# A change to a kernel

A Trainium2 kernel in raw Bass for eight cores. Each change is traced through the code before it is run; then its result is given, and at the end why.

## The inputs

From the reference program:

~~~python
D_MODEL = 1024
BATCH = 8
SEQ = 2048
DEPTH = 4
DEC_BATCH = 32
DEC_SEQ = 64
PAST_LEN = 1024
CHUNK = 64
HEAD_DIM = 64
N_HEADS = 8
KV_HEADS = 2
GROUP = N_HEADS // KV_HEADS
WINDOW = 128
WIN_CHUNKS = WINDOW // CHUNK
ATTN_WIDTH = N_HEADS * HEAD_DIM
KV_WIDTH = KV_HEADS * HEAD_DIM
CONV_DIM = 256
CONV_W = 3
MEM_HEADS = 4
MEM_WIDTH = MEM_HEADS * HEAD_DIM
N_MEM = 256
MIX_WIDTH = ATTN_WIDTH + CONV_DIM + MEM_WIDTH
SPLIT_IDX = [ATTN_WIDTH, ATTN_WIDTH + KV_WIDTH, ATTN_WIDTH + 2 * KV_WIDTH,
             ATTN_WIDTH + 2 * KV_WIDTH + CONV_DIM, ATTN_WIDTH + 2 * KV_WIDTH + 2 * CONV_DIM,
             ATTN_WIDTH + 2 * KV_WIDTH + 3 * CONV_DIM]
IN_WIDTH = ATTN_WIDTH + 2 * KV_WIDTH + 3 * CONV_DIM + MEM_WIDTH
D_FF = ((8 * D_MODEL // 3 + 255) // 256) * 256
EPS = 1e-6
ATTN_SCALE = HEAD_DIM ** -0.5
NEG = -1e30
kernel_name = "hymba_swa_sink_shortconv_memxattn_stream"
def setup_inputs(seed: int = 0) -> dict:
    key = jax.random.key(seed)
    ks = jax.random.split(key, 24)
    f32 = jnp.float32
    nrm = lambda k, shape, scale: jax.random.normal(k, shape, f32) * scale
    gain = lambda k, shape: 1.0 + 0.05 * jax.random.normal(k, shape, f32)
    win_rows = min(WINDOW, PAST_LEN)
    return {
        "x_prompt": nrm(ks[0], (BATCH, SEQ, D_MODEL), 1.0),
        "x_sample": nrm(ks[1], (DEC_BATCH, DEC_SEQ, D_MODEL), 1.0),
        "mem_prompt": nrm(ks[2], (BATCH, N_MEM, D_MODEL), 1.0),
        "cache_win_k": nrm(ks[3], (DEPTH, DEC_BATCH, win_rows, KV_HEADS, HEAD_DIM), 1.0),
        "cache_win_v": nrm(ks[4], (DEPTH, DEC_BATCH, win_rows, KV_HEADS, HEAD_DIM), 1.0),
        "cache_conv": nrm(ks[5], (DEPTH, DEC_BATCH, CONV_W - 1, CONV_DIM), 1.0),
        "cache_mem_k": nrm(ks[6], (DEPTH, DEC_BATCH, N_MEM, MEM_HEADS, HEAD_DIM), 1.0),
        "cache_mem_v": nrm(ks[7], (DEPTH, DEC_BATCH, N_MEM, MEM_HEADS, HEAD_DIM), 1.0),
        "attn_norm_g": gain(ks[8], (DEPTH, D_MODEL)),
        "w_in": nrm(ks[9], (DEPTH, D_MODEL, IN_WIDTH), D_MODEL ** -0.5),
        "q_norm_g": gain(ks[10], (DEPTH, HEAD_DIM)),
        "k_norm_g": gain(ks[11], (DEPTH, HEAD_DIM)),
        "sinks": nrm(ks[12], (DEPTH, N_HEADS), 0.5),
        "conv_w": nrm(ks[13], (DEPTH, CONV_W, CONV_DIM), CONV_W ** -0.5),
        "mem_norm_g": gain(ks[14], (DEPTH, D_MODEL)),
        "w_mem_kv": nrm(ks[15], (DEPTH, D_MODEL, 2 * MEM_WIDTH), D_MODEL ** -0.5),
        "mq_norm_g": gain(ks[16], (DEPTH, HEAD_DIM)),
        "mk_norm_g": gain(ks[17], (DEPTH, HEAD_DIM)),
        "out_norm_g": gain(ks[18], (DEPTH, MIX_WIDTH)),
        "w_out": nrm(ks[19], (DEPTH, MIX_WIDTH, D_MODEL), MIX_WIDTH ** -0.5),
        "ffn_norm_g": gain(ks[20], (DEPTH, D_MODEL)),
        "w_gate_up": nrm(ks[21], (DEPTH, D_MODEL, 2 * D_FF), D_MODEL ** -0.5),
        "w_down": nrm(ks[22], (DEPTH, D_FF, D_MODEL), D_FF ** -0.5),
    }
~~~

## The kernel

This version passes the check below. Parts that the changes do not touch are left out, as marked.

~~~python
import numpy as np
from contextlib import ExitStack
import concourse.bass as bass
import concourse.mybir as mybir
from concourse.bass_utils import run_bass_kernel_spmd
F32 = mybir.dt.float32
BF16 = mybir.dt.bfloat16
AF = mybir.ActivationFunctionType
ALU = mybir.AluOpType
DEPTH = 4
D = 1024
NCORES = 8
NG = 4
T = 576
TP = 512
# ... lines 16 to 21 left out
ORDER = [(2 * h + i, l) for h in range(2) for l in range(DEPTH) for i in range(2)]
NS = len(ORDER)
LAST = NS - 1
XBUF = [[0, 1, 2, 3], [4, 5, 6, 7], [8, 9, 0, 1], [2, 3, 4, 5]]
ITEMS = ["w0", "m0", "w1", "w2", "w3", "ws", "m1", "ms"]
NI = len(ITEMS)
BEFORE = [next((t for t in range(s) if ORDER[t] == (ORDER[s][0] - 1, ORDER[s][1])), -1) for s in range(NS)]
# ... lines 29 to 43 left out
    def mark(self, *key):
        self.n += self.by
        self.value[key] = self.n
        return self.sem, self.by
    def at(self, *key):
        return self.sem, self.value.get(key, 0)
# ... lines 50 to 52 left out
    def wait_ge(self, sem, value):
        if self.e is not None and self.seen.get(sem.name, 0) < value:
            self.seen[sem.name] = value
            self.e.wait_ge(sem, value)
class Nothing:
    def then_inc(self, sem, by):
        return self
    def wait_ge(self, sem, value):
        return self
    def matmul(self, *a, **k):
        return self
    def activation(self, **k):
        return self
    def tensor_tensor(self, **k):
        return self
# ... lines 68 to 73 left out
    def memset(self, *a):
        return self
# ... lines 76 to 79 left out
def build_program():
    nc = bass.Bass("TRN2", target_bir_lowering=False)
    L = DEPTH
# ... lines 83 to 86 left out
    xT_in = din("xT", [NG, 4, 128, 2 * T])
# ... lines 88 to 96 left out
    yT = dout("yT", [NG, 4, 128, 2 * T])
# ... lines 98 to 118 left out
    with ExitStack() as es:
        def sb(name, shape, dt):
            return es.enter_context(nc.sbuf_tensor(name, shape, dt))
        def signal(name, by=1):
            return Signal(es.enter_context(nc.semaphore(name)), by)
        xp = [sb("x%d" % i, [128, 2, T], F32) for i in range(10)]
        xa = sb("xa", [128, 8, T], BF16)
        mx = sb("mx", [128, 8, T], BF16)
        uq = sb("uq", [128, 8, T], BF16)
        kf = sb("kf", [128, T], F32)
        kh = sb("kh", [128, T], BF16)
# ... lines 130 to 133 left out
        a_f = sb("a_f", [128, 4, T], F32)
        pb = sb("pb", [128, 2, T + 2], F32)
        yb = sb("yb", [128, 2, T], F32)
        psm = sb("psm", [128, 2, 4], F32)
        sq = [sb("sq%d" % i, [128, 2, T], F32) for i in range(2)]
        sqs = [sb("sqs%d" % i, [128, T], BF16) for i in range(2)]
        sqh = sb("sqh0", [128, T], BF16)
        rs = [sb("rs%d" % i, [128, T], F32) for i in range(4)]
        pT = [sb("pT%d" % i, [128, 2, 512], BF16) for i in range(4)]
        pTs = [sb("pTs%d" % i, [128, 512], BF16) for i in range(2)]
        den = [sb("den%d" % i, [128, 512], F32) for i in range(2)]
# ... lines 145 to 152 left out
        esink = sb("esink", [128, L * 4], F32)
# ... lines 154 to 158 left out
        wb = [sb("w%d" % i, [128, 2048], BF16) for i in range(NW)]
        mrstd = sb("mrstd", [128, 256], F32)
        act = sb("act", [128, NJ, T], BF16)
        xs = [xa[:].rearrange("p a t -> p (a t)").bitcast(F32)[:, 2 * T * i:2 * T * i + 2 * T].rearrange("p (a t) -> p a t", a=2)
              for i in range(2)]
        ps = [es.enter_context(nc.psum_tensor("ps%d" % i, [128, 1024], F32)) for i in range(4)]
        mm_in, mm_hn, mm_sc, mm_pv = signal("mm_in"), signal("mm_hn"), signal("mm_sc"), signal("mm_pv")
        mm_ns, mm_out, mm_up, mm_dn, mm_mem = signal("mm_ns"), signal("mm_out"), signal("mm_up"), signal("mm_dn"), signal("mm_mem")
        a_uq, a_sqh, a_ln, a_rs, a_v = signal("a_uq"), signal("a_sqh"), signal("a_ln"), signal("a_rs"), signal("a_v")
        a_sq, a_exp, a_dln, a_den, a_silu = signal("a_sq"), signal("a_exp"), signal("a_dln"), signal("a_den"), signal("a_silu")
        a_mem, a_sink, a_cb, a_lift = signal("a_mem"), signal("a_sink"), signal("a_cb"), signal("a_lift")
# ... lines 170 to 176 stand in the diff
        ld_mvc = [signal("ld_mvc%d" % i, 16) for i in range(4)]
        ld_m = [signal("ld_m%d" % i, 16) for i in range(4)]
        st_g, st_p = [signal("st_g%d" % i, 16) for i in range(4)], [signal("st_p%d" % i, 16) for i in range(2)]
        st_y, st_m, st_d = [signal("st_y%d" % i, 16) for i in range(4)], [signal("st_m%d" % i, 16) for i in range(4)], signal("st_d", 16)
# ... lines 181 to 187 stand in the diff
        def gcol(l, j, n=1):
            return gtab[:, l * GL + j: l * GL + j + n]
        def xc(g, c):
            return xp[XBUF[g][c // 2]][:, c % 2, :]
        def xpair(g, i):
            return xp[XBUF[g][i]]
        def mc(c):
            return xp[8 + c // 4][:, c // 2 % 2, 256 * (c % 2):256 * (c % 2) + 256]
        def mpair(i):
            return xp[8 + i // 2][:, i % 2, 0:512]
        def u2(u, n=H):
            return halves(ps[u][:], n)
        def vones(i, h):
            return vall[:, i, h:h + 2, :].rearrange("p b n -> p (b n)")
        def memn(l):
            if l == 0:
                return [act[:, c, 0:256] for c in range(8)]
            w = wb[place["memn", l] % NW]
            return [w[:, 256 * c:256 * c + 256] for c in range(8)]
        mst = [den[i // 2][:, 256 * (i % 2):256 * (i % 2) + 256] for i in range(4)]
        mrs = [pT[i][:].rearrange("p a b -> p (a b)").bitcast(F32)[:, 0:256] for i in range(2)]
        def x_ready(s, i):
            g, l = ORDER[s]
            return ld_x[XBUF[g][i]].at(g) if l == 0 else v_x.at("dn", s - 2, 2 * i + 1, 1)
        def place_of(k, h=None):
            item, lo = ITEMS[k], slice(0, 128) if h is None else slice(64 * h, 64 * h + 64)
            if item == "ms":
# ... lines 215 to 223 stand in the diff
                return v.rearrange("p (c t) -> p c t", c=2)
            return v if item[0] == "m" else v.rearrange("p (a t) -> p a t", a=4)
        def emptied(n):
            kind, a, *b = tiles[n]
            if kind == "in":
                return mm_in.at(a, {0: "q1", 1: "q3", 2: "v", 6: "m1", 4: "cc1", 5: "cx1", 3: "cb1"}[b[0]])
            if kind == "out":
                return mm_out.at(a, 2 * b[0] + 1, 1) if a == LAST else mm_out.at(a, 2 * b[0] + 1)
            if kind == "up":
                return mm_up.at(a, b[0], 1)
            if kind == "dn":
                return mm_dn.at(a, b[0], 1, b[1])
            return mm_mem.at(a, "k1" if b == [7] else "v1")
        def tensor_program(e):
            w = Waits(e)
            free = {}
            def tile(*key, k=8):
                n = place[key]
                width = WD.shape[-1] if key[0] == "dn" else 2048
                w.wait_ge(*ld_w[n % NW].at(n))
                return wb[n % NW][:, 0:width].rearrange("p (k n) -> p k n", k=k)
            def bank(u):
                for b in (u, (u, 0), (u, 1)):
                    if b in free:
                        for sem, value in free[b] if isinstance(free[b], list) else [free[b]]:
                            w.wait_ge(sem, value)
            def half_product(u, b, wv, co, src, si, chunk=None):
                for kc in range(8):
                    if chunk is not None:
                        w.wait_ge(*chunk(kc))
                    m = e.matmul(ps[u][:, 512 * b:512 * b + H], wv[:, kc, co:co + 128], src[:, kc, H * si:H * si + H], start=kc == 0,
# ... lines 255 to 259 left out
            def sums(u, ones, src, sem, by, first=True, last=True):
                for si in range(2):
                    m = e.matmul(ps[u][:, 512 * si:512 * si + H], ones[:], src[:, H * si:H * si + H], start=first, stop=last)
                m.then_inc(sem, by)
            def inputs(s):
                g, l = ORDER[s]
                cols = {"q0": (0, 0), "q1": (0, 128), "q2": (1, 0), "q3": (1, 128), "k": (2, 0), "v": (2, 128), "m0": (6, 0),
                        "m1": (6, 128), "cc0": (4, 0), "cc1": (4, 128), "cx0": (5, 0), "cx1": (5, 128), "cb0": (3, 0), "cb1": (3, 128)}
                for name in INPUTS:
# ... lines 269 to 285 left out
                    if name == "v":
                        for tt in range(5):
                            t0 = 128 * tt if tt < 4 else 448
                            o = ps[u][:, 128 * tt:128 * tt + 128]
# ... lines 290 to 298 left out
            def memory(l, ua, ub):
# ... lines 300 to 302 left out
                for c in range(2):
                    for kc in range(8):
                        w.wait_ge(*v_mem.at(l, "n", kc))
                        m = e.matmul(ps[ua][:, 512 * c:512 * c + 256], wv[:, kc, 128 * c:128 * c + 128], mn[kc], start=kc == 0, stop=kc == 7)
# ... lines 307 to 310 left out
                for kt in range(2):
                    for kc in range(8):
                        m = e.matmul(ps[ub][:, 512 * kt:512 * kt + 256], mn[kc][:, 128 * kt:128 * kt + 128], wv[:, kc, :], start=kc == 0,
# ... lines 314 to 317 left out
                for c in range(2):
                    w.wait_ge(*a_mem.at(l, "q%d" % c))
                    e.matmul(ps[ua][:, 512 * c:512 * c + 256], bd64[:], sqs[c][:, 0:256], start=True, stop=True).then_inc(
                        *mm_mem.mark(l, "s%d" % c))
                free[ua] = a_mem.at(l, "l1")
            def scores(s, k):
                g, l = ORDER[s]
                item = ITEMS[k]
# ... lines 326 to 331 left out
                w.wait_ge(*v_car.at(BEFORE[s]))
                if item[0] == "w" and item != "ws":
                    p = int(item[1])
                    qc = 128 * p
                    for kd in range(0 if 4 * g + p > 0 else 1, 2):
                        for h in range(2):
                            lo = slice(64 * h, 64 * h + 64)
                            if kd:
                                keys = kh[lo, qc:qc + 128]
                            elif p:
                                keys = kh[lo, qc - 128:qc]
                            else:
                                keys = kcar[l][lo, :]
                            m = e.matmul(ps[us[h]][:, 512 * kd:512 * kd + 512], keys, uq[lo, 0:4, qc:qc + 128], start=True, stop=True,
                                         tile_position=(64 * h, 0))
                elif item == "ws":
                    w.wait_ge(*ld_c["kcT"].at(s))
                    for kd in range(2):
                        for h in range(2):
                            lo = slice(64 * h, 64 * h + 64)
                            keys = kh[lo, 448:576] if kd else kcT[lo, :]
                            m = e.matmul(ps[us[h]][:, 256 * kd:256 * kd + 256], keys, uq[lo, 0:4, TP:T], start=True, stop=True,
                                         tile_position=(64 * h, 0))
                elif item == "ms":
                    w.wait_ge(*v_uq.at(s, "m1"))
                    w.wait_ge(*ld_c["mkcT"].at(s))
                    for c in range(2):
                        for kt in range(2):
                            for h in range(2):
                                lo = slice(64 * h, 64 * h + 64)
                                m = e.matmul(ps[us[h]][:, 128 * c + 64 * kt:128 * c + 64 * kt + 64], mkcT[lo, c, 128 * kt:128 * kt + 128],
                                             uq[lo, 4 + c, TP:T], start=True, stop=True, tile_position=(64 * h, 0))
                else:
                    c = int(item[1])
                    w.wait_ge(*v_uq.at(s, "m%d" % c))
                    w.wait_ge(*v_mem.at(l, "k%d" % c))
                    for kt in range(2):
                        for h in range(2):
                            lo = slice(64 * h, 64 * h + 64)
                            m = e.matmul(ps[us[h]][:, 512 * kt:512 * kt + 512], mkh[l][lo, c, 128 * kt:128 * kt + 128], uq[lo, 4 + c, 0:TP],
                                         start=True, stop=True, tile_position=(64 * h, 0))
                m.then_inc(*mm_sc.mark(s, k))
                free[us[0]] = a_exp.at(s, k, 0)
                free[us[1]] = a_exp.at(s, k, 1)
            def values(s, k):
                g, l = ORDER[s]
                item = ITEMS[k]
                u = 3
# ... lines 380 to 386 stand in the diff
                        for kd in range(2):
                            m = e.matmul(ps[u][:, 512 * h:512 * h + 256], vones(4 if kd else 9, h), pTs[h][:, 256 * kd:256 * kd + 256],
                                         start=kd == 0, stop=kd == 1)
                        m.then_inc(*mm_pv.mark(s, k, h))
                elif item == "ms":
                    for i in range(4):
                        w.wait_ge(*ld_mvc[i].at(s))
                    for h in range(2):
                        for c in range(2):
                            for kt in range(2):
                                m = e.matmul(ps[u][:, 512 * h + 64 * c:512 * h + 64 * c + 64], vones(26 + 2 * kt + c, h),
                                             pp[h][:, 0, 128 * c + 64 * kt:128 * c + 64 * kt + 64], start=kt == 0, stop=kt == 1)
                        m.then_inc(*mm_pv.mark(s, k, h))
                elif item[0] == "m":
                    c = int(item[1])
                    w.wait_ge(*v_mem.at(l, "v1"))
                    for h in range(2):
                        for kt in range(2):
                            m = e.matmul(ps[u][:, 512 * h:512 * h + 512], vones(10 + 4 * l + 2 * kt + c, h), pp[h][:, kt, :], start=kt == 0,
                                         stop=kt == 1)
                        m.then_inc(*mm_pv.mark(s, k, h))
# ... lines 408 to 419 stand in the diff
                for c in range(8):
                    for si in range(2):
                        for k in range(NJ):
                            if k % 11 == 0:
                                wv = tile("dn", s, c, k // 11, k=11)
                            if k == 0:
                                bank((0, si))
                            if c == 0 and si == 0:
                                w.wait_ge(*v_act.at(s, k))
                            m = e.matmul(ps[0][:, 512 * si:512 * si + H], wv[:, k % 11, :], act[:, k, H * si:H * si + H], start=k == 0,
                                         stop=k == NJ - 1)
# ... lines 431 to 435 left out
            def attention(s):
# ... lines 437 to 447 left out
                for k in range(NI):
                    if k + 1 < NI:
                        scores(s, k + 1)
                    values(s, k)
                    fill(FILL[2 + k])
                    if k == NI - 2:
# ... lines 454 to 457 left out
                        sums(1, ones512, sqs[0], *mm_ns.mark(s, "a1"), first=False)
# ... lines 459 to 488 left out
            def last_sums(si):
                w.wait_ge(*v_sqs.at(LAST, "h", si))
                bank((3, 1))
                e.matmul(ps[3][:, 512:512 + H], ones1024[:], sqs[0][:, H * si:H * si + H], start=True, stop=True).then_inc(
# ... lines 493 to 508 left out
            def xsums(s):
# ... lines 510 to 513 left out
                sums(1, ones1024, sqs[1], *mm_ns.mark(s, "x1"), first=False)
# ... lines 515 to 523 left out
            def tokens():
                for i in range(4):
                    w.wait_ge(*a_mem.at("t", i))
                    for j in range(2):
                        m = e.matmul(ps[1][:, 0:256], ones1024[:], sqs[i % 2][:, 256 * j:256 * j + 256], start=i + j == 0, stop=i + j == 4)
# ... lines 529 to 545 left out
        def scalar_program(e):
# ... lines 547 to 564 left out
            def head(s, name, before=None):
# ... lines 566 to 568 left out
                if name[0] != "c":
                    if before is not None:
                        w.wait_ge(*mm_hn.at(s, before))
# ... lines 572 to 576 left out
            def inputs(s):
                sums = [name[1:] for name in INPUTS if name[0] == "."]
                for n, name in enumerate(INPUTS):
# ... lines 580 to 583 left out
                    elif name[0] == ".":
                        head_norm(s, name[1:])
                    elif name == "k":
# ... lines 587 to 589 left out
                    elif name == "v":
                        u = bank_of["v"]
                        w.wait_ge(*mm_in.at(s, "v"))
                        if s:
                            w.wait_ge(*v_car.at(s - 1))
                        e.activation(out=vtok[:, 0:4], in_=ps[u][:, 0:512].rearrange("p (t h n) -> p t h n", t=4, h=2), func=AF.Copy)
                        e.activation(out=vtok[64:128, 4], in_=ps[u][64:128, 512:640].rearrange("p (t n) -> p t n", t=2),
                                     func=AF.Copy).then_inc(*a_v.mark(s))
                    elif name in ("cb0", "cb1"):
                        w.wait_ge(*mm_in.at(s, name))
                        e.activation(out=halves(a_f[:, int(name[2]), :]), in_=u2(bank_of[name]), func=AF.Copy).then_inc(*a_cb.mark(s, name))
                    elif name not in ("cx0", "cx1"):
# ... lines 602 to 604 left out
                    if n == H3 and s:
                        w.wait_ge(*v_add.at(s - 1, "h2"))
                        square(sq[0][:], xpair(ORDER[s - 1][0], 3)[:], s - 1, "h3")
                    if name == "cx1" and s == 0:
                        memory(0, 1, 2)
            def memory(l, ua, ub):
                for c in range(2):
                    w.wait_ge(*mm_mem.at(l, "k%d" % c))
                    if l:
                        w.wait_ge(*v_at.at(2 * l - 1, NI - 1))
                    e.activation(out=mst[c], in_=ps[ua][:, 512 * c:512 * c + 256], func=AF.Copy).then_inc(*a_mem.mark(l, "k%d" % c))
# ... lines 616 to 619 left out
                for kt in range(2):
                    w.wait_ge(*mm_mem.at(l, "v%d" % kt))
                    e.activation(out=mst[2 + kt], in_=ps[ub][:, 512 * kt:512 * kt + 256], func=AF.Copy).then_inc(*a_mem.mark(l, "v%d" % kt))
                for c in range(2):
                    w.wait_ge(*mm_mem.at(l, "s%d" % c))
                    e.activation(out=mrs[c], in_=ps[ua][:, 512 * c:512 * c + 256], func=AF.Ln, bias=EPS).then_inc(*a_mem.mark(l, "l%d" % c))
# ... lines 626 to 628 left out
            def exps(s, k):
                g, l = ORDER[s]
                item = ITEMS[k]
                w.wait_ge(*mm_sc.at(s, k))
                for h in range(2):
                    u, p = 1 + h, pT[2 * (k % 2) + h]
                    if item == "ws":
                        e.activation(out=pTs[h][:, 0:256], in_=ps[u][:, 0:256], func=AF.Exp, scale=0.125)
                        m = e.activation(out=pTs[h][64:128, 256:512], in_=ps[u][64:128, 256:512], func=AF.Exp, scale=0.125)
                    else:
                        if k > 1:
                            w.wait_ge(*mm_pv.at(s, k - 2, h))
                        if item == "ms":
                            m = e.activation(out=p[:, 0, 0:256], in_=ps[u][:, 0:256], func=AF.Exp, scale=0.125)
                        else:
                            k0 = 1 if k == 0 and g == 0 else 0
                            m = e.activation(out=p[:, k0:2, :], in_=u2(u, 512)[:, k0:2, :], func=AF.Exp, scale=0.125)
                    m.then_inc(*a_exp.mark(s, k, h))
            def weigh(s, k):
                item = ITEMS[k]
                n = {"ms": 128, "ws": 256}.get(item, 512)
                d = den[k % 2]
                if item[0] == "m":
                    if k > 1:
                        w.wait_ge(*v_at.at(s, k - 2))
                    for h in range(2):
                        w.wait_ge(*mm_pv.at(s, k, h))
                        m = e.activation(out=d[64 * h:64 * h + 64, 0:n], in_=ps[3][64 - 64 * h:128 - 64 * h, 512 * h:512 * h + n],
                                         func=AF.Ln)
                else:
                    for h in range(2):
                        w.wait_ge(*mm_pv.at(s, k, h))
                        m = e.activation(out=place_of(k, h), in_=raw_values(k, h), func=AF.Copy)
                    m.then_inc(*a_lift.mark(s, k))
                    w.wait_ge(*v_den.at(s, k))
                    m = e.activation(out=d[:, 0:n], in_=d[:, 0:n], func=AF.Ln)
                m.then_inc(*a_dln.mark(s, k))
                w.wait_ge(*a_dln.at(s, k))
                e.activation(out=d[:, 0:n], in_=d[:, 0:n], func=AF.Exp, scale=-1.0).then_inc(*a_den.mark(s, k))
            def xsquare(s, i):
                w.wait_ge(*x_ready(s, i))
                w.wait_ge(*mm_in.at(s - 1, "cb1"))
                if i > 1:
                    w.wait_ge(*v_add.at(s, "x%d" % (i - 1)))
                square(xs[1 if i == 0 else 0], xpair(ORDER[s][0], i)[:], s, "x%d" % i)
            def hsquare(s, i):
                w.wait_ge(*v_x.at("out", s, 2 * i + 1))
                if i == 0:
                    w.wait_ge(*v_sqs.at(s, "mem"))
                elif i == 1:
# ... lines 679 to 681 left out
                square(sq[1 if i == 0 else 0][:], xpair(ORDER[s][0], i)[:], s, "h%d" % i)
            def attention(s):
                more = s < LAST
# ... lines 685 to 690 left out
                for k in range(NI):
                    if k + 1 < NI:
                        exps(s, k + 1)
                    if k == NI - 1:
# ... lines 695 to 698 left out
                    if k == NI - 2:
                        w.wait_ge(*v_at.at(s, ITEMS.index("ws")))
                        w.wait_ge(*v_sqs.at(s, "conv"))
                        square(sq[1][:], a_f[:, 0:2, :], s, "a0")
                        w.wait_ge(*v_add.at(s - 1, "h3"))
                        square(sq[0][:], a_f[:, 2:4, :], s, "a1")
                    if SQ_FIRST:
                        weigh(s, k)
                    if k in XSQUARE and more:
                        xsquare(s + 1, XSQUARE.index(k))
                w.wait_ge(*v_at.at(s, NI - 1))
                w.wait_ge(*v_sqs.at(s, "a0"))
                square(sq[1][:], pb[:, :, 0:T], s, "mem")
                if more:
# ... lines 713 to 729 left out
            def last_norm():
# ... lines 731 to 735 left out
                for si in range(2):
                    t = slice(H * si, H * si + H)
                    for i in range(4):
                        w.wait_ge(*v_x.at("out", s, 2 * i + 1, si))
                        e.activation(out=squares4[i][:, :, t], in_=xpair(ORDER[s][0], i)[:, :, t], func=AF.Square).then_inc(
                            *a_sq.mark(s, "h%d" % i, si))
                    w.wait_ge(*mm_ns.at(s, "h", si))
                    e.activation(out=r[:, t], in_=ps[3][:, 512:512 + H], func=AF.Ln, bias=EPS).then_inc(*a_ln.mark(s, "h", si))
                    w.wait_ge(*a_ln.at(s, "h", si))
                    e.activation(out=r[:, t], in_=r[:, t], func=AF.Exp, scale=-0.5).then_inc(*a_rs.mark(s, "h", si))
            w.wait_ge(*ld_g.at())
            for l in range(L):
                m = e.activation(out=esink[:, 4 * l:4 * l + 4], in_=gcol(l, 42, 4), func=AF.Exp)
# ... lines 749 to 753 left out
            for i in range(4):
                w.wait_ge(*ld_m[i].at())
# ... lines 756 to 759 left out
            e.activation(out=mrstd[:], in_=ps[1][:, 0:256], func=AF.Ln, bias=EPS).then_inc(*a_mem.mark("tl"))
# ... lines 761 to 771 left out
        def vector_program(e):
# ... lines 773 to 778 left out
            def fold(src, o, *key):
                e.tensor_tensor(out=sqs[o][:], in0=src[:, 0, :], in1=src[:, 1, :], op=ALU.add).then_inc(*v_sqs.mark(*key))
            def gather(two, *key):
                e.tensor_tensor(out=two[1][:], in0=two[1][:], in1=two[0][:], op=ALU.add).then_inc(*v_add.mark(*key))
            def head_scale(s, name):
                l = ORDER[s][1]
# ... lines 785 to 787 left out
            def inputs(s):
                g, l = ORDER[s]
                for n, name in enumerate(INPUTS):
# ... lines 791 to 794 left out
                    elif name in ("cx0", "cx1"):
# ... lines 796 to 798 left out
                    elif name == "k":
# ... lines 800 to 804 left out
                    elif name == ".k":
                        keys(s)
                        hscale(s - 1, 6, 7)
                    elif name == "v":
                        u = bank_of["v"]
                        w.wait_ge(*a_v.at(s))
                        if g == NG - 1:
                            w.wait_ge(*st_g[3].at(s - 2))
                            e.tensor_copy(out=stg[0][:], in_=ps[u][:, 384:512]).then_inc(*v_stg.mark(s, "vp"))
                        w.wait_ge(*st_g[1].at(s - 1))
                        e.tensor_copy(out=stg[1][64:128, :], in_=ps[u][64:128, 512:640]).then_inc(*v_stg.mark(s, "v"))
                        hscale(s - 1, 2, 6)
                    elif name == "cb0":
# ... lines 818 to 828 left out
            def convolution(s, part):
                if part == 0:
                    borders(s)
                elif part < 3:
                    taps(s, part - 1)
                elif part == 3:
                    tails(s)
                else:
                    c = part - 4
                    w.wait_ge(*a_cb.at(s, "cb%d" % c))
                    w.wait_ge(*v_cnv.at(s, c, 5))
                    e.tensor_tensor(out=yb[:, c, :], in0=a_f[:, c, :], in1=yb[:, c, :], op=ALU.mult).then_inc(*v_cb.mark(s, "cb%d" % c))
            def hscale(s, c0, c1):
                if s < 0:
                    return
                g, l = ORDER[s]
# ... lines 845 to 848 left out
            def products(s, c):
                w.wait_ge(*mm_in.at(s, "cx%d" % c))
                w.wait_ge(*a_uq.at(s, "cc%d" % c))
                e.tensor_tensor(out=halves(pb[:, c, 2:2 + T]), in0=u2(bank_of["cx%d" % c]), in1=halves(uq[:, 6 + c, :]),
                                op=ALU.mult).then_inc(*v_pb.mark(s, "cx%d" % c))
            def borders(s):
                g, l = ORDER[s]
                if g == 0:
                    e.memset(pb[:, :, 0:2], 0.0)
                else:
                    w.wait_ge(*v_ptl.at(BEFORE[s], "car"))
                    e.tensor_copy(out=pb[:, :, 0:2], in_=pcar[l][:])
                w.wait_ge(*ld_cv.at())
                e.tensor_copy(out=psm[:, :, 0:2], in_=cv[:, 16 * l:16 * l + 16].rearrange("p (c s r) -> p c s r", c=2, s=4)[:, :, g, :])
                w.wait_ge(*v_pb.at(s, "cx1"))
                e.tensor_copy(out=psm[:, :, 2:4], in_=pb[:, :, 2 + TP:4 + TP]).then_inc(*v_cnv.mark(s, "psm"))
            def taps(s, c):
                l = ORDER[s][1]
                col = [gcol(l, 36 + 2 * r + c) for r in range(3)]
                w.wait_ge(*v_cnv.at(s, "psm"))
                e.tensor_scalar(out=yb[:, c, :], in0=pb[:, c, 0:T], scalar1=col[0], scalar2=None, op0=ALU.mult).then_inc(*v_cnv.mark(s, c, 0))
                for r in (1, 2):
                    w.wait_ge(*v_cnv.at(s, c, r - 1))
                    e.scalar_tensor_tensor(out=yb[:, c, :], in0=pb[:, c, r:r + T], scalar=col[r], in1=yb[:, c, :], op0=ALU.mult,
                                           op1=ALU.add).then_inc(*v_cnv.mark(s, c, r))
            def tails(s):
                g, l = ORDER[s]
                for r in range(3):
                    for c in range(2):
                        col = gcol(l, 36 + 2 * r + c)
                        w.wait_ge(*v_cnv.at(s, c, 2 + r))
                        y = yb[:, c, TP:TP + 2]
                        if r == 0:
                            m = e.tensor_scalar(out=y, in0=psm[:, c, 0:2], scalar1=col, scalar2=None, op0=ALU.mult)
                        else:
                            m = e.scalar_tensor_tensor(out=y, in0=psm[:, c, r:r + 2], scalar=col, in1=y, op0=ALU.mult, op1=ALU.add)
                        m.then_inc(*v_cnv.mark(s, c, 3 + r))
                w.wait_ge(*st_p[0].at(s - 1))
                e.tensor_copy(out=ptl[0][:], in_=pb[:, :, T:T + 2]).then_inc(*v_ptl.mark(s, 0))
                if g == NG - 1:
                    w.wait_ge(*st_p[1].at(s - 2))
                    e.tensor_copy(out=ptl[1][:], in_=pb[:, :, TP:TP + 2]).then_inc(*v_ptl.mark(s, 1))
                else:
                    e.tensor_copy(out=pcar[l][:], in_=pb[:, :, TP:TP + 2]).then_inc(*v_ptl.mark(s, "car"))
            def keys(s):
                g, l = ORDER[s]
# ... lines 895 to 897 left out
                if g == NG - 1:
                    scale(kf[:, 384:TP], kf[:, 384:TP], gcol(l, 33), r[:, 384:TP], *v_stg.mark(s, "kp"))
                scale(kf[:, TP:T], kf[:, TP:T], gcol(l, 33), r[:, TP:T], *v_stg.mark(s, "k"))
            def memory_tokens(l):
# ... lines 902 to 904 left out
                    w.wait_ge(*a_mem.at("tr"))
                for c, mn in enumerate(memn(l)):
                    scale(mn, mc(c), gcol(l, 16 + c), mrstd[:], *v_mem.mark(l, "n", c))
            def memory(l):
                for c in range(2):
                    w.wait_ge(*a_mem.at(l, "r%d" % c))
                    scale(mst[c], mst[c], gcol(l, 35), mrs[c], *v_mem.mark(l, "f%d" % c))
                for c in range(2):
                    w.wait_ge(*v_mem.at(l, "f%d" % c))
                    e.tensor_copy(out=mkh[l][:, c, :], in_=mst[c]).then_inc(*v_mem.mark(l, "k%d" % c))
                for kt in range(2):
# ... lines 916 to 929 stand in the diff
                if k < 2 and s in (0, *(t + 1 for t in MEMSTEP)):
                    for i in range(4):
                        w.wait_ge(*st_m[i].at(MEMSTEP[s - 1] if s else 0))
# ... lines 933 to 941 stand in the diff
                    w.wait_ge(*mm_pv.at(s, k, h))
                    m = e.tensor_copy(out=place_of(k, h), in_=raw_values(k, h))
                m.then_inc(*v_lift.mark(s, k))
            def divide(s, k):
                item = ITEMS[k]
                n = {"ms": 128, "ws": 256}.get(item, 512)
# ... lines 948 to 955 stand in the diff
                e.tensor_tensor(out=o, in0=o, in1=d, op=ALU.mult).then_inc(*v_at.mark(s, k))
            def out_scale(s, name, c0, c1):
                l = ORDER[s][1]
                r = rsb(s, name)
                src, m0 = {"a": (a_f, 0), "conv": (yb, 4), "mem": (pb, 6)}[name]
                for c in range(c0, c1):
                    scale(mx[:, m0 + c, :], src[:, c, 0:T], gcol(l, 24 + m0 + c), r[:], *v_mx.mark(s, name, c))
            def xadd(s, i):
                c, si = i // 2, i % 2
                o = xc(ORDER[s][0], c)[:, H * si:H * si + H]
                w.wait_ge(*mm_dn.at(s, c, si, 1))
                w.wait_ge(*(v_x.at("out", s, c, 1) if s == LAST else v_x.at("out", s, c)))
                e.tensor_tensor(out=o, in0=ps[0][:, 512 * si:512 * si + H], in1=o, op=ALU.add).then_inc(*v_x.mark("dn", s, c, si))
            def attention(s):
                g, l = ORDER[s]
                due = [0]
                def xadds(upto):
                    while s and due[0] < min(upto, 16):
                        xadd(s - 1, due[0])
                        due[0] += 1
                more = s < LAST
# ... lines 977 to 983 stand in the diff
                        denominators(s, k)
# ... lines 985 to 992 stand in the diff
                    if k == CONV:
                        w.wait_ge(*mm_up.at(s - 1, NJ - 1, 1))
                        out_scale(s, "conv", 0, 2)
                    if k == NI - 2:
                        w.wait_ge(*a_sq.at(s, "a0"))
                        w.wait_ge(*mm_ns.at(s, "x1"))
                        fold(sq[1], 1, s, "a0")
                        w.wait_ge(*a_sq.at(s, "a1"))
                        w.wait_ge(*mm_ns.at(s, "conv"))
                        fold(sq[0], 0, s, "a1")
                    if k == NI - 2 and more:
# ... lines 1004 to 1011 left out
                if g < NG - 1:
                    e.tensor_copy(out=kcar[l][:], in_=kh[:, 384:512])
                    e.tensor_copy(out=vcar[l], in_=vtok[:, 3]).then_inc(*v_car.mark(s))
                if more:
# ... lines 1016 to 1020 left out
                if more:
# ... lines 1022 to 1036 left out
            def xscale(s, c0, c1):
                g, l = ORDER[s]
# ... lines 1039 to 1043 left out
            def hadd(s, c):
                g, l = ORDER[s]
# ... lines 1046 to 1048 left out
                e.tensor_tensor(out=o, in0=u2(TURN[c % 4]), in1=o, op=ALU.add).then_inc(*v_x.mark("out", s, c))
            def outputs(s):
                more = s < LAST
                if more:
# ... lines 1053 to 1056 left out
                for c in range(3, 7):
                    if more:
# ... lines 1059 to 1066 left out
            def last_outputs():
                s = LAST
                g, l = ORDER[s]
                for si in range(2):
# ... lines 1071 to 1079 left out
                    t = slice(H * si, H * si + H)
                    e.tensor_tensor(out=sqs[0][:, t], in0=sq[1][:, 0, t], in1=sq[1][:, 1, t], op=ALU.add).then_inc(*v_sqs.mark(s, "h", si))
                last_scale(1, 0, 8)
            def last_hadd(c, si):
                b = (8 * si + c) % 7
                o = xc(ORDER[LAST][0], c)[:, H * si:H * si + H]
                w.wait_ge(*mm_out.at(LAST, c, si))
                w.wait_ge(*x_ready(LAST, c // 2))
                e.tensor_tensor(out=o, in0=ps[b // 2][:, 512 * (b % 2):512 * (b % 2) + H], in1=o, op=ALU.add).then_inc(
                    *v_x.mark("out", LAST, c, si))
            def last_gather(i, si):
                t = slice(H * si, H * si + H)
# ... lines 1092 to 1095 left out
                e.tensor_tensor(out=sq[1][:, :, t], in0=sq[1][:, :, t], in1=squares4[i][:, :, t], op=ALU.add).then_inc(
                    *v_add.mark(LAST, "h%d" % i, si))
            def last_scale(si, c0, c1):
                g, l = ORDER[LAST]
                t = slice(H * si, H * si + H)
# ... lines 1101 to 1125 left out
            w.wait_ge(*ld_g.at())
# ... lines 1127 to 1146 left out
        def gpsimd_program(e):
            w = Waits(e)
            for n, key in enumerate(tiles):
# ... lines 1150 to 1153 left out
                src = WD[ORDER[key[1]][1], key[3], key[2]] if key[0] == "dn" else WA[
                    key[1] if key[0] == "mem" else ORDER[key[1]][1], key[2] + {"in": 0, "mem": 0, "out": 9, "up": 13}[key[0]]]
                if n >= NW:
                    w.wait_ge(*emptied(n - NW))
                if n == 0:
                    w.wait_ge(*ld_x[XBUF[0][2]].at(0))
                e.dma_start(out=wb[n % NW][:, 0:src.shape[-1]], in_=src).then_inc(*ld_w[n % NW].mark(n))
        def caches(e, w, s):
            g, l = ORDER[s]
            w.wait_ge(*mm_pv.at(s - 1, NI - 1, 1))
            e.dma_start(out=kcT[:], in_=kcT_in[l, g]).then_inc(*ld_c["kcT"].mark(s))
            e.dma_start(out=vc, in_=vc_in[l, g].rearrange("p (h n) -> p h n", h=2)).then_inc(*ld_c["vc"].mark(s))
            e.dma_start(out=mkcT[:], in_=mkcT_in[l, g].rearrange("(c p) k -> p c k", p=128)).then_inc(*ld_c["mkcT"].mark(s))
            for i in range(4):
                kt, c = i // 2, i % 2
                e.dma_start(out=mvc[:, i], in_=mvc_in[l, g, 128 * kt:128 * kt + 128, 128 * c:128 * c + 128].rearrange(
                    "p (h n) -> p h n", h=2)).then_inc(*ld_mvc[i].mark(s))
        def sync_program(e):
            w = Waits(e)
            def load_x(g, i):
                b = XBUF[g][i]
                e.dma_start(out=xp[b][:], in_=xT_in[g, i]).then_inc(*ld_x[b].mark(g))
            def heads_out(s):
                g, l = ORDER[s]
                w.wait_ge(*v_stg.at(s, "k"))
                e.dma_start(out=o_ks[l, g, :, 64:128], in_=kf[:, TP:T]).then_inc(*st_g[0].mark(s))
                if g == NG - 1:
                    w.wait_ge(*v_stg.at(s, "kp"))
                    e.dma_start(out=o_kp[l], in_=kf[:, 384:TP]).then_inc(*st_g[2].mark(s))
                w.wait_ge(*v_ptl.at(s, 0))
                e.dma_start(out=o_cs[l, :, :, g, :], in_=ptl[0][:]).then_inc(*st_p[0].mark(s))
                if g == NG - 1:
                    w.wait_ge(*v_ptl.at(s, 1))
# ... lines 1187 to 1191 left out
            def memory_out(l):
                for c in range(2):
                    w.wait_ge(*v_mem.at(l, "f%d" % c))
# ... lines 1195 to 1198 left out
            def store_y(s):
                g = ORDER[s][0]
                if g == 0:
                    w.wait_ge(*v_mem.at(DEPTH - 1, "n", 7))
# ... lines 1203 to 1208 left out
                for i in range(4):
                    if s == LAST and i == 3:
                        for c, t0, t1, si in ((0, 0, T, 1), (1, 0, H, 0), (1, H, T, 1)):
                            w.wait_ge(*v_x.at("dn", s, 6 + c, si))
                            e.dma_start(out=yT[g, 3, :, T * c + t0:T * c + t1], in_=xpair(g, 3)[:, c, t0:t1]).then_inc(*st_y[3].mark(g, c, si))
# ... lines 1214 to 1220 left out
            e.dma_start(out=gtab[:], in_=gtab_in).then_inc(*ld_g.mark())
            for i in range(4):
                load_x(0, i)
            for i in range(4):
                e.dma_start(out=mpair(i), in_=memT_in[i]).then_inc(*ld_m[i].mark())
            e.dma_start(out=cv[:], in_=cv_in).then_inc(*ld_cv.mark())
            w.wait_ge(*ld_w[8 % NW].at(8))
# ... lines 1228 to 1235 left out
            for s in range(NS):
                if s and ORDER[s - 1][1] == L - 1:
# ... lines 1238 to 1243 left out
            for st in stores:
# ... lines 1245 to 1250 left out
        with nc.Block() as block:
            @block.tensor
            def _(e):
                tensor_program(e)
            @block.scalar
            def _(e):
                scalar_program(e)
            @block.vector
            def _(e):
                vector_program(e)
            @block.gpsimd
            def _(e):
                gpsimd_program(e)
            @block.sync
# ... lines 1265 to 1270 left out
def _prep_shared(inp):
    L = DEPTH
# ... lines 1273 to 1297 left out
    def cols(v):
        return np.asarray(v, np.float32).reshape(8, 128).T
# ... lines 1300 to 1318 left out
def _prep_core(inp, core):
    L = DEPTH
    xp = np.asarray(inp["x_prompt"][core], np.float32)
    xs = np.asarray(inp["x_sample"][4 * core:4 * core + 4], np.float32)
    xT = np.empty((NG, D, T), np.float32)
    for g in range(NG):
        xT[g, :, 0:TP] = xp[TP * g:TP * (g + 1)].T
# ... lines 1326 to 1343 left out
def kernel(**inputs):
    L = DEPTH
# ... lines 1346 to 1351 left out
    for core in range(NCORES):
# ... lines 1353 to 1367 left out
    for core in range(NCORES):
# ... lines 1369 to 1383 left out
~~~

## The check

Each version is built for the chip and then run in the instruction-level simulator with its race detector on. The run must end, and the outputs must be finite and agree with the reference within bounds. A version can fail by a data race, a semaphore race, a deadlock, NaN or inf, wrong values, a read of memory that it has not written, or a refusal by the build. The simulator fills memory that was never written with NaN and refuses most reads of bytes that still belong to an earlier tile.

## Change 1, to the kernel above

~~~diff
--- before.py
+++ after.py
@@ -170,7 +170,7 @@
         v_set, v_uq, v_kf, v_kh, v_stg = signal("v_set"), signal("v_uq"), signal("v_kf"), signal("v_kh"), signal("v_stg")
         v_add, v_sqs, v_xa, v_mx, v_x = signal("v_add"), signal("v_sqs"), signal("v_xa"), signal("v_mx"), signal("v_x")
         v_act, v_pb, v_cb, v_den, v_at = signal("v_act"), signal("v_pb"), signal("v_cb"), signal("v_den"), signal("v_at")
-        v_msk, v_car, v_ptl, v_cnv, v_mem, v_lift = [signal(n) for n in ("v_msk", "v_car", "v_ptl", "v_cnv", "v_mem", "v_lift")]
+        v_car, v_ptl, v_cnv, v_mem, v_lift = [signal(n) for n in ("v_car", "v_ptl", "v_cnv", "v_mem", "v_lift")]
         ld_w = [signal("ld_w%d" % i, 16) for i in range(NW)]
         ld_x = [signal("ld_x%d" % i, 16) for i in range(10)]
         ld_g, ld_cv, ld_c = signal("ld_g", 16), signal("ld_cv", 16), {k: signal("ld_" + k, 16) for k in ("kcT", "vc", "mkcT")}
@@ -181,7 +181,7 @@
         stores = st_g + st_p + st_y + st_m + [st_d]
         signals = [mm_in, mm_hn, mm_sc, mm_pv, mm_ns, mm_out, mm_up, mm_dn, mm_mem, a_uq, a_sqh, a_ln, a_rs, a_v, a_sq, a_exp, a_dln,
                    a_den, a_silu, a_mem, a_sink, a_cb, a_lift, v_lift, v_set, v_uq, v_kf, v_kh, v_stg, v_add, v_sqs, v_xa, v_mx, v_x, v_act, v_pb, v_cb,
-                   v_den, v_at, v_msk, v_car, v_ptl, v_cnv, v_mem, ld_g, ld_cv] + ld_w + ld_x + list(ld_c.values()) + ld_mvc + ld_m + stores
+                   v_den, v_at, v_car, v_ptl, v_cnv, v_mem, ld_g, ld_cv] + ld_w + ld_x + list(ld_c.values()) + ld_mvc + ld_m + stores
         squares4 = [sq[1], sq[0], xs[0], xs[1]]
         rs_slot = {}
         bank_of = {name: TURN[i % 4] for i, name in enumerate(INPUTS)}
@@ -215,9 +215,17 @@
                 return pb[lo, :, TP:T]
             if item[0] == "m":
                 return pb[lo, int(item[1]), 0:TP]
-            return a_f[lo, :, TP:T] if item == "ws" else a_f[lo, :, 128 * int(item[1]):128 * int(item[1]) + 128]
+            if item == "ws":
+                return a_f[lo, :, TP:T]
+            return a_f[lo, :, 128 * int(item[1]):128 * int(item[1]) + 128].rearrange("p a (c t) -> p c a t", c=2)
+        def chunks(ap):
+            return ap.rearrange("p (c a t) -> p c a t", c=2, a=4)
+        def window_bank(lo, h):
+            return ps[3][lo, :].rearrange("p (c h a t) -> p c h a t", c=2, h=2, a=4)[:, :, h]
         def raw_values(k, h):
             item = ITEMS[k]
+            if item[0] == "w" and item != "ws":
+                return window_bank(slice(64 * h, 64 * h + 64), h)
             n = {"ms": 128, "ws": 256}.get(item, 512)
             v = ps[3][64 * h:64 * h + 64, 512 * h:512 * h + n]
             if item == "ms":
@@ -380,7 +388,7 @@
                 bank(u)
                 pp = pT[2 * (k % 2):2 * (k % 2) + 2]
                 for h in range(2):
-                    w.wait_ge(*(v_msk.at(s, k, h) if item in ("w0", "w1", "w2", "w3") else a_exp.at(s, k, h)))
+                    w.wait_ge(*a_exp.at(s, k, h))
                 if item == "ws":
                     w.wait_ge(*ld_c["vc"].at(s))
                     for h in range(2):
@@ -408,12 +416,20 @@
                 else:
                     p = int(item[1])
                     w.wait_ge(*a_v.at(s))
-                    k0 = 0 if 4 * g + p > 0 else 1
+                    before = p - 1 if p else 5 + l
+                    first = 4 * g + p == 0
+                    def block(kd, c, h, lo=slice(0, 128), **more):
+                        return e.matmul(ps[u][:, 512 * c + 256 * h:512 * c + 256 * h + 256], vones(p if kd else before, h)[lo], pp[h][lo, kd, :].rearrange(
+                                            "p (a t) -> p a t", a=4)[:, :, 64 * c:64 * c + 64], **more)
+                    low, high = slice(0, 64), slice(64, 128)
                     for h in range(2):
-                        for kd in range(k0, 2):
-                            vi = p if kd else p - 1 if p else 5 + l
-                            m = e.matmul(ps[u][:, 512 * h:512 * h + 512], vones(vi, h), pp[h][:, kd, :], start=kd == k0, stop=kd == 1)
-                        m.then_inc(*mm_pv.mark(s, k, h))
+                        block(1, 0, h, low, start=True, stop=first, tile_position=(0, 0))
+                        if not first:
+                            block(0, 1, h, high, start=True, stop=False, tile_position=(64, 0))
+                    for h in range(2):
+                        if not first:
+                            block(0, 0, h, start=False, stop=True)
+                        block(1, 1, h, start=first, stop=True).then_inc(*mm_pv.mark(s, k, h))
                 free[u] = [a_dln.at(s, k), v_lift.at(s, k)] if item[0] == "m" else [v_den.at(s, k), a_lift.at(s, k)]
             def down(s):
                 free[0, 0] = free[0, 1] = free[0]
@@ -916,14 +932,6 @@
                     w.wait_ge(*a_mem.at(l, "v%d" % kt))
                     e.tensor_copy(out=mvb[l][:, 2 * kt:2 * kt + 2], in_=mst[2 + kt].rearrange("p (c h n) -> p c h n", c=2, h=2)).then_inc(
                         *v_mem.mark(l, "v%d" % kt))
-            def masks(s, k):
-                g, l = ORDER[s]
-                for h in range(2):
-                    p = pT[2 * (k % 2) + h]
-                    w.wait_ge(*a_exp.at(s, k, h))
-                    if k or g:
-                        e.memset(p[0:64, 0, :].rearrange("p (a t) -> p a t", a=4)[:, :, 64:128].bitcast(F32), 0.0)
-                    e.memset(p[64:128, 1, :].rearrange("p (a t) -> p a t", a=4)[:, :, 0:64].bitcast(F32), 0.0).then_inc(*v_msk.mark(s, k, h))
             def denominators(s, k):
                 l = ORDER[s][1]
                 n = 256 if ITEMS[k] == "ws" else 512
@@ -933,9 +941,14 @@
                 w.wait_ge(*a_sink.at())
                 for h in range(2):
                     w.wait_ge(*mm_pv.at(s, k, h))
-                    m = e.tensor_tensor(out=den[k % 2][64 * h:64 * h + 64, 0:n].rearrange("p (a q) -> p a q", a=4),
-                                        in0=ps[3][64 - 64 * h:128 - 64 * h, 512 * h:512 * h + n].rearrange("p (a q) -> p a q", a=4),
-                                        in1=esink[64 * h:64 * h + 64, 4 * l:4 * l + 4].unsqueeze(2).to_broadcast([64, 4, n // 4]), op=ALU.add)
+                    o, sink = den[k % 2][64 * h:64 * h + 64, 0:n], esink[64 * h:64 * h + 64, 4 * l:4 * l + 4]
+                    if ITEMS[k] == "ws":
+                        m = e.tensor_tensor(out=o.rearrange("p (a q) -> p a q", a=4),
+                                            in0=ps[3][64 - 64 * h:128 - 64 * h, 512 * h:512 * h + n].rearrange("p (a q) -> p a q", a=4),
+                                            in1=sink.unsqueeze(2).to_broadcast([64, 4, n // 4]), op=ALU.add)
+                    else:
+                        m = e.tensor_tensor(out=chunks(o), in0=window_bank(slice(64 - 64 * h, 128 - 64 * h), h),
+                                            in1=sink.unsqueeze(1).unsqueeze(3).to_broadcast([64, 2, 4, 64]), op=ALU.add)
                 m.then_inc(*v_den.mark(s, k))
             def lift(s, k):
                 for h in range(2):
@@ -948,8 +961,10 @@
                 o, d = place_of(k), den[k % 2][:, 0:n]
                 if item == "ms":
                     d = d.rearrange("p (c t) -> p c t", c=2)
+                elif item == "ws":
+                    d = d.rearrange("p (a t) -> p a t", a=4)
                 elif item[0] == "w":
-                    d = d.rearrange("p (a t) -> p a t", a=4)
+                    d = chunks(d)
                 if item[0] == "m":
                     w.wait_ge(*v_lift.at(s, k))
                 w.wait_ge(*a_den.at(s, k))
@@ -977,7 +992,6 @@
                 w.wait_ge(*a_sq.at(s, "conv"))
                 w.wait_ge(*mm_ns.at(s - 1, "h"))
                 fold(sq[1], 0, s, "conv")
-                masks(s, 0)
                 for k in range(NI):
                     done = sum(FILL[:2 + k])
                     if ITEMS[k][0] == "w":
@@ -985,8 +999,6 @@
                     else:
                         lift(s, k)
                     xadds((done + 14) // 22)
-                    if k + 1 < NI and ITEMS[k + 1] in ("w1", "w2", "w3"):
-                        masks(s, k + 1)
                     xadds((done + 20) // 22)
                     divide(s, k)
                     xadds((done + 28) // 22)
~~~

### Trace

1. The hunks in order.
 - Signals: `v_msk` leaves the declaration and the `signals` list.
 - `place_of`: a window item's `a_f` target becomes a `p c a t` view. `chunks` and `window_bank` are new, and `raw_values` uses `window_bank` for w0 to w3.
 - `values`, wait: every item now waits on `a_exp` alone.
 - `values`, window branch: matmuls on `ps[3]` are laid out by chunk c per bank, with two row-tiled 64-row products per head.
 - `masks`: removed, with its memsets of `pT`.
 - `denominators`: window items read `window_bank` and write `chunks(o)`.
 - `divide`: `d` is seen through `chunks` for w0 to w3.
 - `attention` on VectorE: both calls of `masks` go.

2. Does the removal lose a wait or a zero? The old memsets cleared p[0:64] of kd=0 for t 64 to 127, and p[64:128] of kd=1 for t 0 to 63. The new products avoid those entries: `block(1, 0, h, low, ...)` uses keys 0 to 63 for chunk 0, and `block(0, 1, h, high, ...)` uses keys 64 to 127 for chunk 1. `block(0, 0, h)` and `block(1, 1, h)` use all 128 keys, which no mask touched. The data come from the exp, and `w.wait_ge(*a_exp.at(s, k, h))` covers both heads before the first product. Closed by that line. All printed uses of `v_msk` are removed.

3. For g=0, p=0 the kd=0 half of `pT` is not written (`k0 = 1`). `first = 4 * g + p == 0` is true, so only blocks (1,0) and (1,1) run. Neither reads kd=0, so no unwritten byte is read.

4. Are the operands legal? `vones(...)[lo]` is [64,128] at partition 0 or 64; the moving operand is [64,4,64], 256 columns, on the same partitions. `tile_position` is (0,0) or (64,0), matching. The output is [128,256], at most half a bank. `before` is p-1 or 5+l, the old indices. The shapes agree.

5. The view shapes. `window_bank` gives column 512c+256h+64a+t, which is what `block` writes. Its shape is [64,2,4,64]. `place_of(k, h)` on `a_f` gives [64,2,4,64] with token 128p+64c+t, the right one. `chunks(o)` of 512 columns has the same shape, and the sink goes [64,4] to [64,1,4,1], then broadcasts. In `divide` both sides are [128,2,4,64]. Item "ws" keeps its former layout everywhere. Closed.

6. Can different row tiles collide in PSUM? The order for p>0 is: low h0 to bank 0, high h0 to bank 1, low h1 to bank 0, high h1 to bank 1. The Trainium skill's PSUM page forbids different row tiles from sharing a bank at one time. Neighbouring low and high products use different banks, and MATMULs start and complete in program order. High h0 (bank 1) and low h1 (bank 0) also differ. The full-array `block(0, 0, 0)` follows high h1, again in the other bank. No fault is shown there.

7. Do the accumulation groups survive? Take s=0, w1 (p=1), bank 0.
 - Block (1,0,h=0) with `start=True` writes columns 0 to 255 and sets their bits.
 - Block (1,0,h=1) with `start=True` targets columns 256 to 511 of the same bank and all four quadrants. The PSUM page states that such a start clears the bits of the entire 2 KiB bank on the written quadrants. The bits of columns 0 to 255 are now clear.
 - Block (0,0,h=0) with `start=False` finds clear bits and overwrites, so the own-chunk keys of head half 0 are lost from both value and denominator.
 - Block (0,0,h=1) still finds its bits set and adds correctly.
 Bank 1 behaves alike: `block(0, 1, 1, high, start=True)` clears the bits left by h=0, then `block(1, 1, 0, start=False)` overwrites. On a chip the results are finite and wrong in every window item but the first. For w0 at g=0 each group stops at once, so it is safe there.

8. Who reads while TensorE still writes? The signal is `block(1, 1, h=first...)`, that is `block(1, 1, h, start=first, stop=True).then_inc(*mm_pv.mark(s, k, h))`. For h=0 it fires before `block(0, 0, 1)` to bank 0 and `block(1, 1, 1)` to bank 1. The VectorE loop does `w.wait_ge(*mm_pv.at(s, k, h))` per head and at h=0 reads partitions 64 to 127 of both banks. TensorE meanwhile writes all 128 partitions of these banks.

9. Does anything order that pair? Formerly head h had a bank to itself, at 512h, so a per-head signal released the whole bank. Now both heads share both banks, and the h=0 wait does not cover the h=1 writes. `bank(u)` waits only before the group. With s=0, w0 the sequence is (1,0,0), (1,0,1), (1,1,0)+signal, (1,1,1): VectorE may read bank 1, columns 0 to 255, while (1,1,1) writes bank 1, columns 256 to 511. The bytes differ but bank and quadrants 2 and 3 are shared, and the PSUM page says disjoint columns still collide. For w1 both banks are exposed, with two 256-column products outstanding.

10. The same holds for ScalarE: `weigh` waits per head and copies `raw_values(k, 0)` from partitions 0 to 63 of both banks while h=1 is written. Also, the VectorE h=1 read uses partitions 0 to 63 of both banks, where the ScalarE h=0 copy reads; no printed wait orders them. Previously those two were in different banks.

11. Does `pT` reuse stay ordered? `exps` for k waits `mm_pv.at(s, k - 2, h)`, and the last reader of `pp[h]` is block (1,1,h), which carries that increment. TensorE completes in order, so this closes. `free[u]` still names `v_den` and `a_lift`, whose increments follow both heads' reads.

12. Weighing. Two faults stand. The bank conflict of steps 8 to 10 exists from the first window item, and the run meets it with the race detector on. The cleared bits of step 7 give wrong values on a chip on every schedule, but show only from w1. The bank conflict comes earlier, so the forecast is a race on `ps[3]`, with step 7's cleared bits as the close second.

Verdict before the run: it fails with a data race (chance of passing: 8 in 100).

### Result

The version failed with a data race.

~~~text
PsumBankConflict: PSUM bank conflict (core 0): Activation READ(ps3) and the earlier PE WRITE(ps3) both use PSUM bank 7, partitions 0-31, and nothing orders them: the earlier instruction is PE instruction #320 and engine Activation is only synchronized with PE instructions through #319.
Prior Instruction I-440 :  PE Matmult out=[dt.float32@ps3_set+768:[[1024, 128], [1, 256]]] in=[dt.bfloat16@pT1_set+576:[[1024, 128], [128, 4], [1, 64]], dt.bfloat16@vall_set+64:[[5760, 128], [1, 128]]] start_tensor_calc=True stop_tensor_calc=True tile_size=(128, 128) tile_position=(0, 0)  update:S[mm_pv]++1
Current Instruction I-28725 : ACT Activation out=[dt.float32@a_f_set:[[2304, 64], [64, 2], [576, 4], [1, 64]]] in=[dt.float32@ps3_set:[[1024, 64], [512, 2], [1, 256]], 0, 1, 0] func=ActivationFunctionType.Copy 
~~~

## Trying a fix

Step 10 found it: the ScalarE copy of head 0 reads both banks while PE #320, `block(1, 1, 1)` at `ps3` column 768, writes bank 7; its wait reaches #319 only. The patch also covers step 10's unordered pair of reads and the cleared bits of step 7.

~~~diff
--- before.py
+++ after.py
@@ -427,5 +427,4 @@
                         if not first:
                             block(0, 1, h, high, start=True, stop=False, tile_position=(64, 0))
-                    for h in range(2):
                         if not first:
                             block(0, 0, h, start=False, stop=True)
@@ -673,9 +672,9 @@
                                          func=AF.Ln)
                 else:
+                    w.wait_ge(*mm_pv.at(s, k, 1))
+                    w.wait_ge(*v_den.at(s, k))
                     for h in range(2):
-                        w.wait_ge(*mm_pv.at(s, k, h))
                         m = e.activation(out=place_of(k, h), in_=raw_values(k, h), func=AF.Copy)
                     m.then_inc(*a_lift.mark(s, k))
-                    w.wait_ge(*v_den.at(s, k))
                     m = e.activation(out=d[:, 0:n], in_=d[:, 0:n], func=AF.Ln)
                 m.then_inc(*a_dln.mark(s, k))
@@ -941,5 +940,5 @@
                 w.wait_ge(*a_sink.at())
                 for h in range(2):
-                    w.wait_ge(*mm_pv.at(s, k, h))
+                    w.wait_ge(*mm_pv.at(s, k, 1))
                     o, sink = den[k % 2][64 * h:64 * h + 64, 0:n], esink[64 * h:64 * h + 64, 4 * l:4 * l + 4]
                     if ITEMS[k] == "ws":
~~~

Both readers now wait for the last product of head 1, and ScalarE copies only after `v_den`, so no two engines share a bank. One loop over h finishes each head's sums before the next `start=True` in that bank, and neighbouring products still alternate banks. `v_den` needs no `a_lift` of the same item, so no cycle arises. The remaining risk is a row-tile rule of the detector first met at w1. Chance of passing: 86 in 100.

The patched version passed the check.

The run passed all checks; no hunk was tested alone, and nothing ran on a chip. The patch cures the fault but adds more order than needed: "ws" kept one bank per head, yet both readers now wait there for h=1 and ScalarE waits for `v_den`. "so no two engines share a bank" holds only for one and the same moment: the engines still use both banks, in turn. Given up are the overlap of VectorE's and ScalarE's reads and that of head 0's reads with head 1's products; at "ws" both were safe.

## Why change 1 failed

A release has to cover every write to the bank and quadrants being read that nothing orders after the read, not only the writes to the reader's own columns: the PSUM page counts a clash by bank and quadrant, whichever bytes are touched, and the message applies that rule. In the kernel before the change, head h had the bank at column `512 * h` to itself, so a signal per head was enough.

A chip would be harmed where the two accesses overlap in time: the PSUM page gives an error and mostly wrong read data for a TensorE write against a ScalarE read, disjoint columns included.

The trace in hindsight. The forecast before the first run was right. Steps 8 to 10 decided it, and step 10 holds the reported pair. Step 9's VectorE example is the same hazard, not the pair reported.

Step 7 is false in "wrong in every window item but the first": w0 is safe at all four steps with g=0, as its own last sentence implies.

The failing run did not show step 7's cleared bits; it stopped at w0, before w1. The patched version lacks that fault: its single loop over h ends head 0's sums in both banks before head 1's `start=True`, which clears bits and leaves the data. Step 10's clash of VectorE and ScalarE reads was not reported either; the earlier `v_den` wait removes it.

To carry over. When a change of PSUM layout puts two heads' outputs into one bank, check that every access by another engine to the same bank and quadrant, a read against a read included, is ordered before or after each read, whichever columns it touches. Check also that no group uses `start=True` there while another group that has begun in that bank and quadrant still has sums to add.
